# A change to a kernel

A Trainium2 kernel in Tile. Each change is traced through the code before it is run; then its result is given, and at the end why.

## The inputs

From the reference program:

~~~python
D_MODEL = 1024
BATCH = 1
SEQ = 512
DEPTH = 2
GRID_W = 64
CTX_LEN = 256
N_EVEN = (DEPTH + 1) // 2
N_ODD = DEPTH // 2
HEAD_DIM_A = 64
E_A = D_MODEL
HEADS_A = E_A // HEAD_DIM_A
E_B = D_MODEL
LORA_W = 64
LORA_A = 64
SHORT_CONV = 3
E_C = 2 * D_MODEL
CONF_CONV = 31
PROJ_EVEN = 4 * E_A + 4 * E_B
EVEN_SPLITS = [E_A, 2 * E_A, 3 * E_A, 4 * E_A, 4 * E_A + E_B, 4 * E_A + 2 * E_B, 4 * E_A + 3 * E_B]
RMS_EPS = 1e-6
LN_EPS = 1e-5
GN_EPS = 64e-5
kernel_name = "hybrid_rwkv7_shortconv_conformer_dit"
_drawn_inputs = setup_inputs
def setup_inputs(seed: int = 0) -> dict:
    key = jax.random.key(seed)
    ks = iter(jax.random.split(key, 40))
    nrm = lambda shape, s: jax.random.normal(next(ks), shape, jnp.float32) * s
    uni = lambda shape, lo, hi: jax.random.uniform(next(ks), shape, jnp.float32, lo, hi)
    D = D_MODEL
    return {
        "x": nrm((BATCH, SEQ, D), 1.0),
        "c": nrm((BATCH, D), 1.0),
        "ctx": nrm((BATCH, CTX_LEN, D), 1.0),
        "c_ctx": nrm((D,), 1.0),
        "mod_w": nrm((DEPTH, D, 3 * D), 0.5 * D ** -0.5),
        "mod_b": nrm((DEPTH, 3 * D), 0.01),
        "g_pre": 1.0 + nrm((DEPTH, D), 0.02),
        "g_post": 1.0 + nrm((DEPTH, D), 0.02),
        "ev_w_in": nrm((N_EVEN, D, PROJ_EVEN), D ** -0.5),
        "ev_w_out": nrm((N_EVEN, E_A + E_B, D), (E_A + E_B) ** -0.5),
        "ev_mu_rkv": uni((N_EVEN, 3, E_A), 0.0, 1.0),
        "ev_mu_wa": uni((N_EVEN, 2, D), 0.0, 1.0),
        "ev_w0": uni((N_EVEN, 2, E_A), -6.0, -0.5),
        "ev_w1": nrm((N_EVEN, 2, D, LORA_W), D ** -0.5),
        "ev_w2": nrm((N_EVEN, 2, LORA_W, E_A), 0.5 * LORA_W ** -0.5),
        "ev_a0": nrm((N_EVEN, 2, E_A), 0.1),
        "ev_a1": nrm((N_EVEN, 2, D, LORA_A), D ** -0.5),
        "ev_a2": nrm((N_EVEN, 2, LORA_A, E_A), 0.5 * LORA_A ** -0.5),
        "ev_k_k": 0.85 + nrm((N_EVEN, E_A), 0.05),
        "ev_k_a": 1.0 + nrm((N_EVEN, E_A), 0.05),
        "ev_r_k": nrm((N_EVEN, 2, HEADS_A, HEAD_DIM_A), 0.1),
        "ev_lnx_w": 1.0 + nrm((N_EVEN, E_A), 0.02),
        "ev_lnx_b": nrm((N_EVEN, E_A), 0.01),
        "ev_sc_w": nrm((N_EVEN, SHORT_CONV, E_B), SHORT_CONV ** -0.5),
        "od_w_in": nrm((N_ODD, D, 3 * E_C), D ** -0.5),
        "od_dw_w": nrm((N_ODD, CONF_CONV, E_C), CONF_CONV ** -0.5),
        "od_dw_b": nrm((N_ODD, E_C), 0.01),
        "od_ln_w": 1.0 + nrm((N_ODD, E_C), 0.02),
        "od_ln_b": nrm((N_ODD, E_C), 0.01),
        "od_w_out": nrm((N_ODD, E_C, D), E_C ** -0.5),
    }
def setup_inputs(seed=0):
    import zlib
    import numpy as np
    out = dict(_drawn_inputs(seed))
    spreads = {}
    factors = {'mod_b': 3.266,
     'g_pre': 3.867,
     'g_post': 6.965,
     'ev_mu_wa': 3.896,
     'ev_w1': 6.425,
     'ev_w2': 6.448,
     'ev_a0': 7.632,
     'ev_k_k': 22.088,
     'ev_k_a': 2.817,
     'ev_lnx_w': 200.0,
     'ev_lnx_b': 200.0,
     'od_dw_b': 8.0,
     'od_ln_w': 133.541,
     'od_ln_b': 200.0,
     'ctx': 3.237,
     'c_ctx': 7.036}
    for name, (base, spread) in spreads.items():
        noise = np.random.default_rng([zlib.crc32(name.encode()), seed]).standard_normal(out[name].shape)
        drawn = base * np.exp(spread * noise) if base else spread * noise
        out[name] = __import__('jax').numpy.asarray(drawn.astype(out[name].dtype))
    for name, factor in factors.items():
        out[name] = (out[name] * factor).astype(out[name].dtype)
    return out
~~~

## The kernel

This version passes the check below. Parts that the changes do not touch are left out, as marked.

~~~python
import math
from contextlib import ExitStack, nullcontext
import concourse.bass as bass
import concourse.tile as tile
from concourse import mybir
from concourse._compat import with_exitstack
F32 = mybir.dt.float32
F32R = mybir.dt.float32r
AF = mybir.ActivationFunctionType
ALU = mybir.AluOpType
PSUM = bass.MemoryType.PSUM
DRAM = bass.MemoryType.DRAM
P = 128
D = 1024
KT = 8
SEQ = 512
CTX = 256
TOK = CTX + SEQ
NPAIR = 8
CH = 64
NCTX = CTX // CH
NLAT = SEQ // CH
NCH = NCTX + NLAT
EC = 2048
NDFT = 79
NPROD = 119
LIGHT_AFTER = ((0, None, 0), (None, 1, 4))
HEAVY_AFTER = ((3, None, 3, 2), (5, None, None, None))
CONV_AFTER = (0, 2, 7, 6)
PA_ORDER = ((0, 1), (1, 0), (1, 1), (0, 0))
HEAVY = ("ANB", "ANBV")
STAGE = ("KLSMVHvF", "OPLSMHF", "OSPLMHFC")
FILL_R = (0, 0, 2, 3, 4, 4, 4, 4)
FILL_Z = (0, 1, 1, 1, 3, 3, 3, 3)
ZR = (slice(0, 64), slice(64, 128))
KAPPA = math.exp(-0.5)
RMS_EPS = 1e-6
LN_EPS = 1e-5
GN_EPS = 64e-5
COLS = ([("c", 8), ("c_ctx", 8)],
# ... lines 41 to 45 left out
def kernel_body(ctx: ExitStack, tc: tile.TileContext, I: dict, out: bass.AP):
    nc = tc.nc
    V, S, G, T = nc.vector, nc.scalar, nc.gpsimd, nc.tensor
    def mm(o, lhsT, rhs, start, stop):
        env["pe"] = T.matmul(o, lhsT, rhs, start=start, stop=stop)
        return env["pe"]
    def mm3(o, ah, al, bh, bl, start, stop, go=mm):
        go(o, ah, bh, start, False)
        go(o, ah, bl, False, False)
        go(o, al, bh, False, stop)
    cp = ctx.enter_context(tc.tile_pool(name="cp", bufs=1))
    dp = ctx.enter_context(tc.tile_pool(name="dp", bufs=1, space=DRAM))
    def const(name, shape, dt=F32):
        return cp.tile(shape, dt, tag=name, name=name)
    ident = const("ident", [P, P])
    epsr = const("epsr", [P, 4])
    G.memset(epsr[:, 0:1], RMS_EPS)
# ... lines 63 to 65 left out
    G.memset(ones, 1.0)
    nc.sync.dma_start(ident, I["ident"])
    colsrc = {
        "g_pre0": I["g_pre"][0], "mod_b0": I["mod_b"][0], "c": I["c"][0], "c_ctx": I["c_ctx"],
# ... lines 70 to 80 left out
        for nm, n in grp:
            colpos[nm] = (gi, off, n)
            off += n
    def col(nm, j, n=1):
        gi, off, _ = colpos[nm]
        return colt[gi][:, off + j : off + j + n]
# ... lines 87 to 93 left out
    ysp = dp.tile([16, P, SEQ], F32, tag="ysp", name="ysp")
    psp = dp.tile([NPAIR, 4, P, SEQ], F32, tag="psp", name="psp")
    x1d = dp.tile([4, P, D], F32, tag="x1d", name="x1d")
    h0d = dp.tile([NPAIR, P, P], F32, tag="h0d", name="h0d")
    dwd = dp.tile([NPROD, EC], F32, tag="dwd", name="dwd")
    gvd = dp.tile([2, D], F32, tag="gvd", name="gvd")
    ps = ctx.enter_context(tc.tile_pool(name="ps", bufs=1, space=PSUM))
    w_in = I["ev_w_in"][0]
    wo = I["ev_w_out"][0]
    ORDER = list(range(8, 16)) + list(range(8))
    env = {"lo": V, "first": False}
    def bank(name, tag):
        return ps.tile([P, 512], F32, tag=tag, name=name, bufs=2 if tag in ("at", "zo") else 1)
    def hilo(src, raw, hi, lo, eng=nc.sync):
        if eng:
            eng.dma_start(raw if len(src.shape) == 2 else raw.rearrange("p (k c) -> p k c", c=src.shape[2]), src)
        else:
            raw = src
        S.copy(hi, raw)
        env["lo"].tensor_tensor(out=lo, in0=raw, in1=hi, op=ALU.subtract)
        return hi, lo
    def outproj(m0, tags, ks, held, early=lambda k: (None, None, None), between={}):
        acc = [[bank(f"o{m0 + m}{n}", tags[2 * m + n]) for n in range(2)] for m in range(2)]
        for k in ks:
            y, yr, ws = early(k)
            if y is None:
                y = op.tile([P, 512], F32R, tag="y", name=f"y{m0}_{k}", bufs=4)
# ... lines 121 to 123 left out
            else:
                if yr is None:
                    yr = op.tile([P, 256], F32, tag="yr", name=f"yr{m0}_{k}", bufs=4)
                hilo(ysp[k, :, m0 * P : m0 * P + 2 * P], yr, yh, yl)
            if k not in held:
                if ws is None:
                    ws = [op.tile([P, D], F32, tag="wr", name=f"wr{m0}_{k}", bufs=3)] + [
                        op.tile([P, D], F32R, tag="w", name=f"w{x}{m0}_{k}", bufs=6) for x in "hl"]
# ... lines 132 to 139 left out
                between[k]()
        return acc
    l0, rs = ExitStack(), ExitStack()
    flip = {"mm": 0, "at": 0}
    I32 = mybir.dt.int32
    RMAGIC = float(0x5F3759DF - (1 << 22) - (1 << 31))
    def ps_mm(name):
        flip["mm"] ^= 1
        return ps.tile([P, 512], F32, tag=f"mm{flip['mm']}", name=name)
    def ps_at(name):
        return ps.tile([P, 512], F32, tag="at", name=name, bufs=2)
    cvp = l0.enter_context(tc.tile_pool(name="cvp", bufs=1, reuse_waits="tile"))
    hlp = rs.enter_context(tc.tile_pool(name="hlp", bufs=1, reuse_waits="tile", side="right"))
    wp = rs.enter_context(tc.tile_pool(name="wp", bufs=2, reuse_waits="tile", side="right"))
    wk = l0.enter_context(tc.tile_pool(name="wk", bufs=1, reuse_waits="tile"))
    NBUF = {"tmp": 3, "bon": 3, "AR": 6, "BK": 2, "BKt": 4, "UV": 2, "E": 2, "PC0": 4, "PC1": 4, "rnq": 2,
            "H": 2}
    SIZE = {"AR": D, "BK": 1536, "BKt": D, "UV": 2 * D, "O": 768, "X": D, "E": 4 * D, "P": 528, "H": 256, "HP": 256,
            "h0": 256, "PC0": 8, "PC1": 8, "rnq": 48, "xtmp": 144}
    def w(tag, name, dt=F32):
        return wk.tile([P, SIZE.get(tag, 512)], dt, tag=tag, name=name, bufs=NBUF.get(tag, 1))
    def ch3(t, x=CH):
        return t.rearrange("p (c x) -> p c x", x=x)
    def small(name, shape):
        return cvp.tile(shape, F32, tag=name, name=name)
# ... lines 165 to 168 left out
    maskE = small("maskE", [P, 3, P])
    scm = small("scm", [P, NLAT * 66])
    sg = small("sg", [P, NLAT, 66])
    cx = small("cx", [P, NLAT, 66])
    Nt = small("Nt", [P, 16, 32])
    ss6 = small("ss6", [P, 16])
    mwB = [cvp.tile([P, SEQ], F32, tag=f"{t}{z}", name=f"mwb{t}{z}") for t in ("tanhl", "xal") for z in range(2)]
    lorl = []
    class Rows:
        def __init__(self, tiles):
            self.tiles = tiles
        def __getitem__(self, key):
            p, kt, c = key
            return self.tiles[kt // 4][p, kt % 4, c]
    hlat = tuple(Rows([hlp.tile([P, 4, SEQ], F32R, tag=t + "0", name=t + "0")]) for t in ("hlh", "hll"))
    mwH = [hlp.tile([P, 4, SEQ], F32, tag=t + "1", name="mw" + t) for t in ("hlh", "hll")]
    hlp.tile([P, 8], F32, tag="pad", name="padh")
# ... lines 186 to 189 left out
    uhs = [ps.tile([P, 512], F32, tag=f"uh{i}", name=f"uh{i}") for i in range(2)]
    half = {}
    def hc(nmh, j):
        return hcol[:, half[nmh] + j : half[nmh] + j + 1]
    def start():
        def rows(gi, eng):
            rw = w(("P", "k_", "v_", "r_")[gi], f"rows{gi}")
            n_all = 0
            for nm, n in COLS[gi]:
                src = colsrc[nm]
                while len(src.shape) > 1:
                    src = src.rearrange("a b -> (a b)" if len(src.shape) == 2 else "a b c -> (a b c)")
                eng.dma_start(rw[n_all : n_all + n, 0:P], src.rearrange("(a b) -> a b", b=P))
                n_all += n
            return rw, n_all
        def turn(gi, rw, n_all):
            pt = ps_at(f"rowsT{gi}")
            T.transpose(pt[:, :n_all], rw[:n_all, 0:P], ident[:n_all, :n_all])
            V.tensor_copy(colt[gi], pt[:, :n_all])
        turn(0, *rows(0, nc.scalar))
        S.activation(s2[:, :, 0], col("c", 0, 8), AF.Silu)
        S.activation(s2[:, :, 1], col("c_ctx", 0, 8), AF.Silu)
        dft = w("xtmp", "dft")[:31, :NPROD]
        tokt = [w("AR", f"tok{j}") for j in range(6)]
        for j in range(6):
            nc.sync.dma_start(tokt[j], I["ctx"][0, j * P : (j + 1) * P, :] if j < 2 else
                              I["x"][0, (j - 2) * P : (j - 1) * P, :])
        uvt = [w("UV", f"uvt{k}") for k in range(2)]
        mws = [E1[:, D * q : D * q + D] for q in range(4)] + [w("X", "mw4"), uvt[1][:, D : 2 * D], uvt[0][:, D : 2 * D]]
        mws = [t.rearrange("p (s c) -> p s c", s=2) for t in mws]
# ... lines 220 to 229 left out
        for n in range(4):
            ns = slice(n * 512, n * 512 + 512)
            dww = w("lwh", "dww3") if n == 3 else cvp.tile([P, SEQ], F32, tag=("cg", "yb", "gz")[n], name=f"dww{n}")
            nc.gpsimd.dma_start(dww[:31], I["od_dw_w"][0, :, ns])
            pw = ps_mm(f"pwh{n}") if n % 2 else uhs[n // 2]
            mm(pw[:NPROD], dft, dww[:31], True, True)
            wh = w(("kk", "kd", "a", "lwl")[n], f"wh{n}")
            with tc.issue_after(sq_.ins):
# ... lines 238 to 241 left out
        def mod_half(a, homes):
            mp = ps.tile([P, 512], F32, tag="zo", name=f"mp{a}", bufs=2)
            V.memset(mp, 0.0)
            mps = []
            for i in range(4):
                for kt in (2 * i, 2 * i + 1):
                    env["last"] = nc.sync.dma_start(mws[homes[kt]], mods[kt * P : (kt + 1) * P, :, a])
                go = pinned()
                for q in (2, 3, 0, 1):
                    kt = 2 * i + q // 2
                    with tc.high_priority() if q != 2 else nullcontext():
                        mp_ = go(mp[32 * q : 32 * q + 2, :], s2[:, kt, :], mws[homes[kt]][:, q % 2], i == 0, i == 3)
                mps.append(mp_.ins)
            return mp, mps
        def mod_cols(a, mp):
# ... lines 257 to 259 left out
            mt = ps.tile([P, 512], F32, tag="zo", name=f"mt{a}", bufs=2)
# ... lines 261 to 272 left out
        def turned(a, mps):
            for kt in range(4 * a, 4 * a + 4):
                for i, (j0, nj, o0) in enumerate(((0, 2, 1), (2, 4, 259))):
                    pt = ps_mm(f"xt{kt}{i}") if kt % 2 else uhs[i]
                    with tc.issue_after(mps[kt // 2]):
                        for j in range(nj):
                            T.transpose(pt[:, j * P : (j + 1) * P], tokt[j0 + j][:, kt * P : (kt + 1) * P], ident)
                    (V.tensor_copy if i else S.copy)(hp[kt][:, o0 : o0 + nj * P], pt[:, : nj * P])
        def made(a):
            for kt in range(4 * a, 4 * a + 4):
                for (z, n, d0) in ((1, CTX, 1), (0, SEQ, 259)):
                    hv = hp[kt][:, d0 : d0 + n]
                    dh_, dl_ = (hch, hcl) if z else hlat
                    S.activation(dh_[:, kt, :], hv, AF.Identity, scale=gsc0[:, kt, z : z + 1], bias=modc0[:, kt, z : z + 1])
                    if z == 0 and kt % 2:
                        S.activation(hv, hv, AF.Identity, scale=gsc0[:, kt, z : z + 1], bias=modc0[:, kt, z : z + 1])
                    else:
                        V.tensor_scalar(out=hv, in0=hv, scalar1=gsc0[:, kt, z : z + 1],
                                        scalar2=modc0[:, kt, z : z + 1], op0=ALU.mult, op1=ALU.add)
                    V.tensor_tensor(out=dl_[:, kt, :], in0=hv, in1=dh_[:, kt, :], op=ALU.subtract)
# ... lines 293 to 308 left out
        for h, t in zip(hlat, ("hlh", "hll")):
            h.tiles.append(hlp.tile([P, 4, SEQ], F32R, tag=t + "1", name=t + "1"))
        made(1)
        first_w["spectra"] = whs, mps[-1]
        V.tensor_scalar(out=omu, in0=col("mu_rkv", 0, 24), scalar1=-1.0, scalar2=1.0, op0=ALU.mult, op1=ALU.add)
        V.tensor_scalar(out=hmu, in0=col("mu_rkv", 0, 24), scalar1=0.5, scalar2=None, op0=ALU.mult)
        V.tensor_scalar(out=owa, in0=col("mu_wa", 0, 16), scalar1=-1.0, scalar2=1.0, op0=ALU.mult, op1=ALU.add)
        V.tensor_scalar(out=hwa, in0=col("mu_wa", 0, 16), scalar1=0.5, scalar2=None, op0=ALU.mult)
        V.tensor_scalar(out=hka, in0=col("k_a", 0, 8), scalar1=0.5, scalar2=None, op0=ALU.mult)
        V.tensor_scalar(out=oka, in0=hka, scalar1=-1.0, scalar2=1.0, op0=ALU.mult, op1=ALU.add)
# ... lines 319 to 337 left out
    def lora(hp, w1, between):
        pwl, pal = (ps.tile([P, 512], F32, tag="zo", name=n, bufs=2) for n in ("pwl", "pal"))
# ... lines 340 to 354 left out
        lorl.extend([cvp.tile([P, SEQ], F32R, tag=f"{t}{z}", name=f"{t}{z}") for z in range(2)] for t in ("tanhl", "xal"))
# ... lines 356 to 365 left out
    def lo_for(nm):
        env["lo"] = V
    def w_half(src, name):
        raw = wp.tile([P, 512], F32, tag="wr", name="wr" + name, bufs=2)
        hi, lo = (wp.tile([P, 512], F32R, tag="w" + x, name=f"w{x}{name}", bufs=3) for x in "hl")
        with tc.high_priority() if env["first"] else nullcontext():
            return hilo(src, raw, hi, lo)
    def early_w(cb, raw):
        res = []
        for b in range(2):
            t = w("AR", f"wk1{b}", F32R)
            src = w_in[512 * b : 512 * b + 512, cb * P : (cb + 1) * P].rearrange("(k p) c -> p k c", p=P)
            res.append(hilo(src, raw[:, 512 * b : 512 * b + 512], t[:, 0:512], t[:, 512:1024]))
        return res
    def load_w(cb, name):
        lo_for(name)
        src = w_in[:, cb * P : (cb + 1) * P].rearrange("(k p) c -> p k c", p=P)
        return [w_half(src[:, 4 * b : 4 * b + 4, :], f"{name}{b}") for b in range(2)]
    def proj(wt, o, h):
        for kt in range(KT):
            ks = slice(kt % 4 * P, kt % 4 * P + P)
            wh, wl = wt[kt // 4]
            mm3(o, wh[:, ks], wl[:, ks], h[0][:, kt, :], h[1][:, kt, :], kt == 0, kt == KT - 1)
    def shifted(pl, res, p, which):
        j, n = which * 8 + p, pl.shape[1]
        S.activation(res, pl, AF.Copy, scale=omu[:, j : j + 1])
        V.scalar_tensor_tensor(out=res[:, 1:n], in0=pl[:, 0 : n - 1], scalar=hmu[:, j : j + 1],
                               in1=res[:, 1:n], op0=ALU.mult, op1=ALU.add)
        V.scalar_tensor_tensor(out=res[:, 0 : n - 1], in0=pl[:, 1:n], scalar=hmu[:, j : j + 1],
                               in1=res[:, 0 : n - 1], op0=ALU.mult, op1=ALU.add)
    def project(p, which, rc=None, between=None):
        nm = "rkv"[which] + str(p)
# ... lines 398 to 408 left out
        rl = cvp.tile([P, SEQ], F32, tag=tag, name="l" + nm)
        shifted(pl, rl, p, which)
        nc.gpsimd.dma_start(psp[p, which], rl)
    def state(lat, x):
        ps_ = [x] if lat else [2 * x, 2 * x + 1]
        m = SEQ // len(ps_)
        return {"lat": lat, "nm": ("l" if lat else "c") + str(x), "p": x,
                "parts": [(p, slice(j * m, (j + 1) * m)) for j, p in enumerate(ps_)]}
    def prep_ctx(b, between=None, st=None, kinds=(1, 2), inner=None, js=(0, 1)):
        st = st or state(False, b)
        for which in kinds:
            nm = "rkv"[which]
            if nm not in st:
                st[nm] = w("r_" if which == 1 and b % 2 else nm + "_", nm + st["nm"])
            for p, cs in [st["parts"][j] for j in js]:
                project(p, which, st[nm][:, cs], inner)
                if between:
                    between()
        return st
    def prep_lat(p):
        st = state(True, p)
        st["H"] = w("h0", f"h0_{p}")[:, 0:P].rearrange("p (z x) -> p z x", z=2)
        for which in (1, 2, 0):
            t = w("rkv"[which] + "_", "rkv"[which] + st["nm"])
            nc.gpsimd.dma_start(t, psp[p, which])
            st["rkv"[which]] = t
        nc.gpsimd.dma_start(st["H"], h0d[p].rearrange("p (z x) -> p z x", z=2))
        return st
    def anchored(st, i):
        es = ExitStack()
        if st is not None and i is not None:
            for x in st["anc"][min(i, len(st["anc"]) - 1)]:
                es.enter_context(tc.issue_after(x))
        return es
    def rsqrt(y, hx, u):
        V.tensor_scalar(out=y.bitcast(I32), in0=hx.bitcast(I32), scalar1=-0.5, scalar2=RMAGIC, op0=ALU.mult, op1=ALU.add)
        for _ in range(3):
            V.tensor_tensor(out=u, in0=y, in1=y, op=ALU.mult)
            V.tensor_tensor(out=u, in0=u, in1=hx, op=ALU.mult)
            V.scalar_tensor_tensor(out=y, in0=u, scalar=1.5, in1=y, op0=ALU.subtract, op1=ALU.mult)
    def light(st, an=None, mid=None):
        la = LIGHT_AFTER[an is not None and an["lat"]]
        with anchored(an, la[0]):
            light0(st)
        for z in range(2):
            with anchored(an, la[z + 1]):
                lightz(st, z)
            if z == 0 and mid:
                mid()
    def light0(st):
        lat, nm, parts = st["lat"], st["nm"], st["parts"]
# ... lines 460 to 477 left out
        def low_(i, z, name):
            pl = ps_at(name)
            if lat:
                mm(pl, lwh[:, i, z, :], lorl[i][z], True, False)
                mm(pl, lwl[:, i, z, :], lorl[i][z], False, True)
            else:
                rows = slice(64 * z, 64 * z + 64)
                for lw, (_, cs) in zip(lws, parts):
                    mm(pl[:, cs], lw[rows, i, :], lorc[i][rows, :], True, True)
            return pl
        sq = w("tmp", "sq" + nm)
        for p, cs in parts:
# ... lines 490 to 496 left out
        V.tensor_scalar(out=hx, in0=ct.rearrange("p (a b) -> p a b", b=32)[:, :, 0], scalar1=1e-24, scalar2=0.5,
                        op0=ALU.max, op1=ALU.mult)
# ... lines 499 to 502 left out
        for p, cs in parts:
# ... lines 504 to 509 left out
    bufs = {}
    def buf(tag, st, z=0):
        key = (tag, st["lat"], st["p"] % 2, z)
        if key not in bufs:
            if tag == "E" and not st["lat"]:
                t = E1[:, st["p"] % 2 * 2 * D : st["p"] % 2 * 2 * D + 2 * D]
            else:
                t = w(tag, "%s%d%d%d" % key)
            bufs[key] = t.rearrange("p (h q x) -> p h q x", h=2, q=16) if tag == "E" else ch3(t, P)
        return bufs[key]
    def lightz(st, z):
        lat, nm, parts, low, kk = (st[x] for x in ("lat", "nm", "parts", "low", "kk"))
# ... lines 522 to 524 left out
        for p, cs in parts:
# ... lines 526 to 531 left out
        for p, cs in parts:
# ... lines 533 to 539 left out
        S.activation(cumf, cumf, AF.Exp, scale=-0.5 * KAPPA)
        PC = w(f"PC{z}", f"PC{nm}{z}")
# ... lines 542 to 544 left out
        for p, cs in parts:
            S.activation(kd[:, cs], a[:, cs], AF.Identity, scale=hka[:, p : p + 1], bias=oka[:, p : p + 1])
        V.tensor_tensor(out=kd, in0=kd, in1=k_, op=ALU.mult)
# ... lines 548 to 555 left out
        V.scalar_tensor_tensor(out=a, in0=a, scalar=1.0, in1=kk, op0=ALU.add, op1=ALU.mult)
        AR = ch3(w("AR", f"AR{nm}{z}"), P)
        BK = ch3(w("BK", f"BK{nm}{z}"), 3 * CH)
# ... lines 559 to 565 left out
        else:
            V.scalar_tensor_tensor(out=AR[:, :, 0:CH], in0=kka, scalar=-1.0, in1=Pr[:, :, 0:CH],
                                   op0=ALU.mult, op1=ALU.mult)
            Pi = Pr[:, :, 1:65]
            V.tensor_tensor(out=AR[:, :, CH:], in0=ch3(r_), in1=Pi[:, :, ::-1] if z else Pi, op=ALU.mult)
        V.scalar_tensor_tensor(out=BK[:, :, ZR[1]], in0=ba, scalar=0.5, in1=iPr, op0=ALU.mult, op1=ALU.mult)
        V.tensor_tensor(out=BK[:, :, ZR[0]], in0=kdc, in1=iPr[:, :, ::-1] if z else iPr, op=ALU.mult)
        S.copy(BK[ZR[1], :, P:], BK[ZR[1], :, ZR[0]])
        st["AR"].append(AR)
        st["BK"].append(BK)
    def pinned(behind=()):
        prev = []
        def go(o, lhsT, rhs, start=True, stop=True, op=mm):
            e = op(o, lhsT, rhs, start, stop)
            if not prev:
                for x in behind:
                    tc.add_manual_dep(e.ins, x.ins.name,
                                      mybir.DependencyInfo(mybir.DependencyClass.Sync, mybir.DependencyReason.DATA),
                                      reason="both banks free")
            if prev:
                tc.add_manual_dep(e.ins, prev[-1].name,
                                  mybir.DependencyInfo(mybir.DependencyClass.NoSync, mybir.DependencyReason.DATA),
                                  reason="written order")
            prev[:] = [e.ins]
            return e
        return go
    def tr(o, a, idn, start, stop):
        return T.transpose(o, a, idn)
    def kb(BK, h, c):
        return BK[ZR[h], c, h * CH : h * CH + P]
    def heavy(st, an=None):
        ha = (None,) * 4 if an is None else HEAVY_AFTER[an["lat"]]
        lat, nm = st["lat"], st["nm"]
        UV = buf("UV", st)
        E = buf("E", st)
        st["UV"], st["E"], st["BKt"] = UV, E, [buf("BKt", st, z) for z in range(2)]
        def pa():
            for gi, (z, g) in enumerate(PA_ORDER if lat else ((0, 0), (1, 0))):
                with anchored(an, ha[gi if lat else 2 * gi]):
                    AR, BK = st["AR"][z], st["BK"][z]
                    m, x = (4, P) if lat else (8, CH)
                    c0 = m * g
                    pas = [ch3(ps_at(f"pa{nm}{z}{g}{h}"), x) for h in range(2)]
                    go = pinned(st["ev"] if lat else ())
                    st["ev"] = []
                    for c in range(m):
                        for h in (1, 0):
                            go(pas[h][:, c, :], kb(BK, h, c0 + c), AR[ZR[h], c0 + c, 0:x])
                    for h in range(2):
                        st["ev"].append(V.tensor_tensor(
                            out=E[:, h, z * NLAT + c0 : z * NLAT + c0 + m, :], in0=pas[h],
                            in1=maskE[:, z * (1 + h) : z * (1 + h) + 1, 0:x].to_broadcast([P, m, x]), op=ALU.mult))
        def pb():
            for z in range(2):
                pbs = [ch3(ps_at(f"pb{nm}{z}{h}")) for h in range(2)]
                go = pinned(st["ev"] if lat else ())
                st["ev"] = []
                for c in range(NLAT):
                    for h in (1, 0):
                        go(pbs[h][:, c, :], kb(st["BK"][z], h, c), ident[ZR[h], ZR[h]], op=tr)
                for h in range(2):
                    st["ev"].append(S.copy(st["BKt"][z][:, :, ZR[h]], pbs[h]))
        def nt():
            for h in range(2):
                for b in range(2):
                    rs = slice(64 * (1 - h) + 32 * b, 64 * (1 - h) + 32 * b + 32)
                    S.copy(Nt[rs], E[rs, h, :, 32 * b : 32 * b + 32])
        def pv():
            pv, v_ = ch3(ps_at(f"pv{nm}")), st["v"]
            for c in range(NLAT):
                for h in range(2):
                    mm(pv[ZR[h], c, :], v_[ZR[h], c * CH : (c + 1) * CH], ctr[ZR[h], ZR[h]], True, True)
            for z in range(2):
                for h in range(2):
                    src = pv[ZR[h]].rearrange("p (j c) x -> p j c x", j=2)
                    dst = UV[ZR[h], z * NLAT : (z + 1) * NLAT, ZR[h]].rearrange("p (j c) x -> p j c x", j=2)
                    S.copy(dst, src if lat or not z else src[:, :, ::-1, :])
        def po():
            if lat:
                bon = st["bon"]
                pb = ps_at("pbon" + nm)
                mm(pb, blk, bon, True, True)
                V.scalar_tensor_tensor(out=bon, in0=pb, scalar=0.5, in1=st["v"], op0=ALU.mult, op1=ALU.mult)
        st["po"], st["pv"] = po, pv
        for x in HEAVY[lat]:
            {"A": pa, "B": pb, "N": nt, "V": pv, "O": po}[x]()
    def solve(st):
        nm, E = st["nm"], st["E"]
        Xt = w("X", "X" + nm)
        X = Xt.rearrange("p (a b) -> p a b", b=32)
        Yt = w("Y", "Y" + nm)
        Y = Yt.rearrange("p (a b) -> p a b", b=16)
# ... lines 658 to 669 left out
    def merge(st):
        nm, E, Y = st["nm"], st["E"], st["Y"]
# ... lines 672 to 675 left out
            for b in range(2):
                rs = slice(64 * z + 32 * b, 64 * z + 32 * b + 32)
                (V.tensor_copy if b else S.copy)(E[rs, 1 - z, :, 32 * b : 32 * b + 32], R1[rs])
        pg = px = uhs[1]
        top = [slice(64 * z, 64 * z + 32) for z in range(2)]
        low = [slice(64 * z + 32, 64 * z + 64) for z in range(2)]
        for q in range(16):
            for z in range(2):
                mm(pg[low[z], q * 32 : q * 32 + 32], E[top[z], 1 - z, q, 32:64], R2[top[z], q, :],
                   True, True)
        for z in range(2):
            (V.tensor_copy if z else S.copy)(Gs[low[z]], ch3(pg[low[z]], 32))
        for q in range(16):
            for z in range(2):
                mm(px[top[z], q * 32 : q * 32 + 32], Gs[low[z], q, :], R1[low[z], q, :], True, True)
        for z in range(2):
            (V.tensor_copy if z else S.copy)(E[top[z], 1 - z, :, 32:64], ch3(px[top[z]], 32))
    cmm = pinned()
    def chain_ctx(st, i):
        UV, E, BKt, AR, PC = (st[x] for x in ("UV", "E", "BKt", "AR", "PC"))
        nm, b, uh, H = st["nm"], st["p"], uhs[0], st.get("H")
        def four(t):
            return t[:, 0:256].rearrange("p (k x) -> p k x", x=CH)
        Hn = four(w("H", f"H{nm}_{i}"))
        st["H"] = Hn
        zo = ps.tile([P, 512], F32, tag="zo", name=f"zo{nm}_{i}", bufs=2)
        kzh = [(2 * z + j, z, 4 * j + (3 - i if z else i), h) for j in range(2) for z in range(2) for h in range(2)]
        zz, uz, u4 = four(zo), four(zo[:, 256:512]), four(uh)
        if i:
            for k, z, c, h in kzh[::-1]:
                cmm(zz[ZR[1 - h], k, :], AR[z][ZR[h], c, 0:CH], H[ZR[h], k, :], k == 3, False)
        for k, z, c, h in kzh:
            e_ = cmm(zz[ZR[1 - h], k, :], E[ZR[h], h, z * NLAT + c, :], UV[ZR[h], 4 * k + i, ZR[h]],
                     not i and k == 0, k == 3)
        Zs = four(cx.rearrange("p c x -> p (c x)"))
        S.copy(Zs, zz)
        for k, z, c, h in kzh:
            cmm(uz[ZR[1 - h], k, :], E[ZR[1 - h], h, z * NLAT + c, :], Zs[ZR[1 - h], k, :])
        for h in range(2):
            u_ = S.copy(UV[ZR[1 - h], i::4, ZR[h]], uz[ZR[1 - h]])
        for k, z, c, h in kzh[::-1]:
            cmm(u4[ZR[h], k, :], BKt[z][:, c, ZR[h]], UV[:, 4 * k + i, ZR[h]])
        def pc(k, i):
            return PC[k // 2][:, 4 * (1 - k % 2 if k // 2 else k % 2) + i :][:, 0:1]
        for k in range(4):
            if i == 0:
                h_ = V.tensor_scalar(out=Hn[:, k, :], in0=u4[:, k, :], scalar1=pc(k, i), scalar2=None, op0=ALU.mult)
            else:
                h_ = V.scalar_tensor_tensor(out=Hn[:, k, :], in0=u4[:, k, :], scalar=pc(k, i),
                                            in1=st["HP"][:, k, :], op0=ALU.mult, op1=ALU.add)
        st.setdefault("anc", []).append([e_.ins, u_.ins, h_.ins])
        if i == NCTX - 1:
            for j in range(2):
                nc.sync.dma_start(h0d[2 * b + j].rearrange("p (z x) -> p z x", z=2), Hn[:, j::2, :])
        else:
            st["HP"] = four(w("HP", f"HP{nm}_{i}"))
            for k in range(4):
                S.activation(st["HP"][:, k, :], Hn[:, k, :], AF.Copy, scale=pc(k, i + 1))
    def scale_H(st, H, i):
        t = w("HP", f"HP{st['nm']}_{i}")[:, 0:P].rearrange("p (z x) -> p z x", z=2)
        for z in range(2):
            S.activation(t[:, z, :], H[:, z, :], AF.Copy, scale=st["PC"][z][:, i : i + 1])
        return t
    def chain_lat(st, i):
        nm, p = st["nm"], st["p"]
        UV, E, BKt, AR, PC = st["UV"], st["E"], st["BKt"], st["AR"], st["PC"]
        uh, nch = ch3(uhs[0]), NLAT
        if i == 0:
            st["HP"] = scale_H(st, st["H"], 0)
            st["O"] = ch3(w("O", f"O{nm}"))
        H, HP = st["H"], st["HP"]
        cs = (i, nch - 1 - i)
        O = st["O"]
        zo = ps.tile([P, 4, CH], F32, tag="zo", name=f"zo{nm}_{i}", bufs=2)
        hz = [(h, z) for z in range(2) for h in range(2)]
        oc = (2, 3) if i < nch // 2 else (3, 2)
        for h, z in hz[::-1]:
            m0_ = cmm(zo[ZR[1 - h], z, :], AR[z][ZR[h], cs[z], 0:CH], H[ZR[h], z, :], z == 1, False)
        st.setdefault("anchor", []).append(m0_.ins)
        for h, z in hz:
            cmm(zo[ZR[1 - h], z, :], E[ZR[h], h, z * nch + cs[z], 0:CH], UV[ZR[h], z * nch + cs[z], ZR[h]],
                False, z == 1)
        Zs = O[:, 8 + 2 * (i % 2) : 10 + 2 * (i % 2), :]
        S.copy(Zs, zo[:, 0:2, :])
        for h, z in hz:
            cmm(uh[ZR[1 - h], z, :], E[ZR[1 - h], h, z * nch + cs[z], 0:CH], Zs[ZR[1 - h], z, :])
        for h, z in hz:
            cmm(zo[ZR[1 - h], oc[z], :], AR[z][ZR[h], cs[z], CH:], H[ZR[h], z, :], z == 0, False)
        for h in range(2):
            u_ = S.copy(UV[ZR[1 - h], i : 2 * nch - i : 2 * nch - 1 - 2 * i, ZR[h]], uh[ZR[1 - h], 0:2, :])
        h_ = None
        if i < nch - 1:
            for h, z in hz[::-1]:
                cmm(uh[ZR[h], 2 + z, :], BKt[z][:, cs[z], ZR[h]], UV[:, z * nch + cs[z], ZR[h]])
            Hn = w("H", f"H{nm}_{i}")[:, 0:P].rearrange("p (z x) -> p z x", z=2)
            for z in range(2):
                h_ = V.scalar_tensor_tensor(out=Hn[:, z, :], in0=uh[:, 2 + z, :],
                                            scalar=PC[z][:, i : i + 1], in1=HP[:, z, :], op0=ALU.mult, op1=ALU.add)
            st["H"] = Hn
            if i < nch - 2:
                st["HP"] = scale_H(st, Hn, i + 1)
        st.setdefault("anc", []).append([x.ins for x in (m0_, u_, h_) if x is not None])
        for h, z in hz:
            cmm(zo[ZR[1 - h], oc[z], :], E[:, h, z * nch + cs[z], CH:], UV[:, z * nch + cs[z], ZR[h]],
                False, z == 1)
        if i < nch // 2:
            S.copy(O[:, i : nch - i : nch - 1 - 2 * i, :], zo[:, 2:4, :])
        else:
            o = O[:, nch - 1 - i : i + 1 : 2 * i + 1 - nch, :]
            V.tensor_tensor(out=o, in0=zo[:, 2:4, :], in1=o, op=ALU.add)
    def gate(p, cb, nm):
        wt = load_w(cb + p, f"{nm}{p}")
        pz = ps_mm(f"p{nm}{p}")
        proj(wt, pz, hlat)
        g = cvp.tile([P, SEQ], F32, tag="gz", name=f"g{nm}{p}")
        S.activation(g, pz, AF.Tanh, scale=0.5)
        V.scalar_tensor_tensor(out=g, in0=g, scalar=1.0, in1=pz, op0=ALU.add, op1=ALU.mult)
        return g
    def finish(st):
        p, Osb = st["p"], st["O"]
        O3 = Osb[:, 0:8, :]
        sq = w("tmp", f"osq{p}")
        rw = wk.tile([P, 32], F32, tag="orq", name=f"orq{p}")
        S.activation(ch3(sq), O3, AF.Square)
        V.tensor_reduce(rw[:, 0:8], ch3(sq), mybir.AxisListType.X, ALU.add)
        V.tensor_scalar(out=rw[:, 0:8], in0=rw[:, 0:8], scalar1=0.5 / CH, scalar2=0.5 * GN_EPS, op0=ALU.mult, op1=ALU.add)
        rsqrt(rw[:, 8:16], rw[:, 0:8], rw[:, 16:24])
        V.tensor_tensor(out=O3, in0=O3, in1=rw[:, 8:16].unsqueeze(2).to_broadcast([P, 8, CH]), op=ALU.mult)
        po = ps.tile([P, 512], F32, tag="zo", name=f"po{p}", bufs=2)
        go = pinned()
        for c in range(NLAT):
            for h in range(2):
                go(po[ZR[h], c * CH : (c + 1) * CH], O3[ZR[1 - h], c, :], ident[ZR[1 - h], ZR[1 - h]])
        gz = w("tmp", f"gz{p}")
        nc.gpsimd.dma_start(gz, psp[p, 3])
        oT = st["bon"]
        V.scalar_tensor_tensor(out=oT, in0=po, scalar=hc("lnx_w", p), in1=oT, op0=ALU.mult, op1=ALU.add)
        V.scalar_tensor_tensor(out=oT, in0=oT, scalar=hc("lnx_b", p), in1=gz, op0=ALU.add, op1=ALU.mult)
        nc.gpsimd.dma_start(ysp[p], oT)
    def fill(p):
        project(p, 0)
        gz = gate(p, 24, "za")
        nc.gpsimd.dma_start(psp[p, 3], gz)
    def after(anchor):
        return tc.issue_after(anchor) if anchor is not None else nullcontext()
    def conv_branch(p, an=None):
        anchors = [None if an is None or x is None else an[x] for x in ((0, 2, 4, 6) if p == 7 else CONV_AFTER)]
# ... lines 823 to 826 left out
        cg = cvp.tile([P, SEQ], F32, tag="cg", name=f"cg{p}")
        S.copy(cg, pcg)
        with after(anchors[1]):
            wt = load_w(48 + p, f"xb{p}")
            pxb = ps_mm(f"pxb{p}")
            proj(wt, pxb, hlat)
        V.tensor_tensor(out=cx[:, :, 1:65], in0=ch3(pxb), in1=ch3(cg), op=ALU.mult)
        yb = cvp.tile([P, SEQ], F32, tag="yb", name=f"yb{p}")
        S.activation(ch3(yb), cx[:, :, 0:64], AF.Copy, scale=hc("sc_w", p))
        for j in (1, 2):
            V.scalar_tensor_tensor(out=ch3(yb), in0=cx[:, :, j : j + 64], scalar=hc("sc_w", 8 * j + p),
                                   in1=ch3(yb), op0=ALU.mult, op1=ALU.add)
        with after(anchors[2]):
            wt = load_w(32 + p, f"bg{p}")
            pbg = ps_mm(f"pbg{p}")
            proj(wt, pbg, hlat)
        V.tensor_tensor(out=yb, in0=pbg, in1=yb, op=ALU.mult)
        with after(anchors[3]):
            gz = gate(p, 56, "zb")
        V.tensor_tensor(out=yb, in0=yb, in1=gz, op=ALU.mult)
# ... lines 847 to 855 left out
    def home(g, q):
        if g % 2:
            return mws[q]
        return mwB[q] if g < 8 else E1[:, 2 * D + 512 * q : 2 * D + 512 * q + 512]
    def rest():
        n = mv["n"]
        mv["n"] += 1
        if n:
            g = n - 1
            half_, kt = g // 8, g % 8
            if kt == 0:
                mv["acc"] = uhs[0] if half_ == 0 else ps.tile([P, 512], F32, tag="zo", name="mpb", bufs=2)
                V.memset(mv["acc"], 0.0)
            go = pinned()
            qs = (3, 2, 1, 0) if g % 2 else (0, 1, 2, 3)
            with tc.issue_after(env["pe"].ins):
                for q in qs:
                    with tc.high_priority() if q != qs[0] else nullcontext():
                        go(mv["acc"][32 * q : 32 * q + 2, :], s2[:, kt, :], home(g, q), kt == 0, kt == KT - 1)
            if kt == KT - 1:
                rested(half_, mv["acc"])
# ... lines 877 to 886 left out
    def rested(half_, acc):
        row = w("HP", f"mrow{half_}")
        mt = ps_at(f"mr{half_}")
        for b in range(2):
            S.copy(row, acc[:, 256 * b : 256 * b + 256])
            for j in range(2):
                T.transpose(mt[:, (2 * b + j) * P : (2 * b + j + 1) * P], row[:, j * P : (j + 1) * P], ident)
        src = mt.rearrange("p (j q x) -> p q j x", j=4, q=4)[:, :, :, 0]
        for dst, u0, n, bias in (((gate0, 0, 2, col("mod_b0", 16, 8)), (modc1[:, 0:8], 2, 2, col("mod_b1", 0, 8)))
# ... lines 896 to 900 left out
    def fills(x):
        for p in range(8):
            if FILL_R[p] == x:
                project(p, 0)
            if FILL_Z[p] == x:
                gz = gate(p, 24, "za")
                nc.gpsimd.dma_start(psp[p, 3], gz)
    sts = [prep_ctx(0, rest)]
    whs, behind = first_w["spectra"]
    with tc.issue_after(behind):
        for ns, wh in whs:
            d_ = nc.gpsimd.dma_start(dwd[0 : NPROD - 1, ns], wh[: NPROD - 1])
            tc.add_manual_dep(d_.ins, behind.name,
# ... lines 914 to 917 left out
    env["first"] = True
    light(sts[0], mid=lambda: sts.append(prep_ctx(1, rest, kinds=(1,), inner=rest, js=(0,))))
    prep_ctx(1, rest, st=sts[1], kinds=(1,), inner=rest, js=(1,))
    heavy(sts[0])
    sts[0]["pv"]()
    solve(sts[0])
    prep_ctx(1, rest, st=sts[1], kinds=(2,), inner=rest)
# ... lines 925 to 930 left out
    for s in range(12):
        st = sts[s]
# ... lines 933 to 942 left out
        for x in STAGE[(s >= 2) + (s >= 4)]:
# ... lines 944 to 966 left out
            elif x == "C":
                conv_branch(s - 3, st["anchor"])
                if s == 10:
                    rs.close()
                    op = rs.enter_context(tc.tile_pool(name="op", bufs=1, reuse_waits="tile", side="right"))
# ... lines 972 to 1007 left out
    op.tile([P, 8], F32, tag="pad", name="pado")
    l0.close()
    with ExitStack() as l1:
        lp = l1.enter_context(tc.tile_pool(name="lp", bufs=1, reuse_waits="tile"))
        BUFS = {"wz": 4, "wa": 10, "wb": 10, "pt": 2, "xr": 8, "a": 4, "pr": 4, "raw": 3}
        def lt(tag, name, dt=F32):
            return (lq if tag in ("xr", "pr") else lp).tile([P, 512 if tag in ("a", "pr") else D], dt, tag=tag, name=name,
                                                            bufs=BUFS[tag])
        def split(src, name, tag):
            raw = lt("raw", name + "r")
            return hilo(src, raw, *(lt(tag, name + x, F32R) for x in "hl"))
        def big(name, shape, dt=F32):
            return lp.tile(shape, dt, tag=name, name=name)
        def dense(name):
            flip["mm"] = (flip["mm"] + 1) % 4
            return bank(name, ("mm0", "mm1", "uh0", "uh1")[flip["mm"]])
        def rstd(ssq, eps):
            r_ = S.activation(ssq[:, 2:3], ssq[:, 2:3], AF.Sqrt, bias=epsr[:, eps : eps + 1], scale=1.0 / D)
            V.reciprocal(ssq[:, 3:4], ssq[:, 2:3])
            return r_
        def gate_rows(layer):
            g = lq.tile([P, D], F32, tag="gg", name="gg1") if layer else lt("wz", "gg0")
            nc.gpsimd.dma_start(g, gvd[layer].unsqueeze(0).to_broadcast([P, D]))
            return g
        def post(m, pss, gg):
            xr = lt("wz", f"x{m}")
            nc.gpsimd.dma_start(xr, I["x"][0, m * P : (m + 1) * P, :])
            ssq = lp.tile([P, 4], F32, tag="ssq", name=f"ssqa{m}", bufs=4)
            t = lp.tile([P, D], F32, tag="pt", name=f"pta{m}", bufs=2)
# ... lines 1037 to 1047 left out
        def norm(m, x1):
            ssq = lp.tile([P, 4], F32, tag="ssq", name=f"ssqb{m}", bufs=4)
            xn = lp.tile([P, D], F32, tag="pt", name=f"xn{m}", bufs=2)
# ... lines 1051 to 1079 left out
        V.tensor_tensor(out=dfl, in0=dfw, in1=dfh, op=ALU.subtract)
        nc.gpsimd.dma_start(dbe, I["dbe"])
        nc.gpsimd.dma_start(dinv, I["dinv"])
        def rows(m):
            norm(m, post(m, acc0[m], gg))
# ... lines 1085 to 1092 left out
            def forward():
                px = [bank(f"px{n}{m}{s}", "zo") for s in range(2)]
                for s in range(2):
                    tp(px[s][:NPROD], dfh, ahl[s], True, False)
                for s in range(2):
                    tp(px[s][:NPROD], dfl, ahl[s], False, True)
                for s in range(2):
                    V.scalar_tensor_tensor(out=pr[s][:NPROD], in0=px[s][:NPROD], scalar=dbe[:, 0:1],
                                           in1=What[:, n * 512 : n * 512 + 512], op0=ALU.add, op1=ALU.mult)
            def back():
                pc = bank(f"pc{n}{m}", "at")
                for b in range(2):
                    bs = slice(256 * b, 256 * b + 256)
                    for s in range(2):
                        tp(pc[64 * s : 64 * s + 64, bs], dinv, pr[s][:NPROD, bs])
                cr = cres[m][n // 2][:, (n % 2) * 512 : (n % 2) * 512 + 512]
                S.copy(cr, pc)
                V.bn_stats(stats[:, m, n, :], cr)
# ... lines 1111 to 1114 left out
        def weights(n):
            for part, tag in ((1, "wa"), (0, "wb")):
                for kt in range(0, KT, 2):
                    c0 = part * EC + n * 512
                    src = w1_in[kt * P : (kt + 2) * P, c0 : c0 + 512].rearrange("(a p) c -> p a c", p=P)
                    w = split(src, f"wc{n}{part}{kt}", tag)
                    for q in range(2):
                        ws[part, kt + q] = [t[:, q * 512 : q * 512 + 512] for t in w]
        def products(n, m):
            ms = slice(m * P, (m + 1) * P)
            pp = []
            for part in (1, 0):
                pu = dense(f"pu{n}{m}{part}")
                for kt in range(KT):
                    wh, wl = ws[part, kt]
                    mm3(pu, h1h[:, kt, ms], h1l[:, kt, ms], wh, wl, kt == 0, kt == KT - 1, mm if n + m < 2 else tp)
                pp.append(pu)
                if late:
                    late.pop(0)()
            return pp
        def gated(n, m, pp):
            a = lt("a", f"a{n}{m}")
            S.activation(a, pp[0], AF.Sigmoid)
            V.tensor_tensor(out=a, in0=pp[1], in1=a, op=ALU.mult)
            ah = lt("wz", f"ah{n}{m}", F32R)
            ahl = [ah[:, 512 * s : 512 * s + 512] for s in range(2)]
            for s in range(2):
                hr, lr = slice(64 * s, 64 * s + 64), slice(64 - 64 * s, 128 - 64 * s)
                S.copy(ahl[s][hr], a[hr])
                V.tensor_tensor(out=ahl[s][lr], in0=a[hr], in1=ahl[s][hr], op=ALU.subtract)
            return ahl
# ... lines 1146 to 1154 left out
        lq = rs.enter_context(tc.tile_pool(name="lq", bufs=1, reuse_waits="tile", side="right"))
        What = lq.tile([NPROD, EC], F32, tag="What", name="What")
# ... lines 1157 to 1167 left out
        for m in range(4):
            mv = lp.tile([P, 4], F32, tag="mv", name=f"mv{m}", bufs=2)
# ... lines 1170 to 1204 left out
        lq.tile([P, 8], F32, tag="pad", name="padq")
# ... lines 1206 to 1208 left out
        ssqs = [lp.tile([P, 4], F32, tag="ssq", name=f"ssqc{m}", bufs=4) for m in range(4)]
        svs = [lp.tile([P, 2, 512], F32, tag="pt", name=f"sv{q}", bufs=2) for q in range(2)]
        KEEP = 4
        for n in range(2):
            sl = slice(n * 512, n * 512 + 512)
            acc = [dense(f"f{n}{m}") if n == 0 else bank(f"f{n}{m}", ("at", "zo")[m // 2]) for m in range(4)]
            wf = {}
            def go(j, m):
                yh, yl = ys[j]
                ms = slice(m * P, (m + 1) * P)
                wh, wl = (t[:, (j % 2) * 512 : (j % 2) * 512 + 512] for t in wf[j // 2])
                mm3(acc[m], yh[:, ms], yl[:, ms], wh, wl, j == 0, j == 15)
# ... lines 1221 to 1247 left out
def _consts():
    import numpy as np
    f = np.float32
    ident = np.eye(P, dtype=f)
# ... lines 1252 to 1257 left out
    for h in range(2):
        k, b = (slice(64 * x, 64 * x + 64) for x in (h, 1 - h))
        m[:, h, 0, :64] = np.tile(i < j, (2, 1))
        m[:, h, 0, 64:] = np.tile(i <= j, (2, 1))
# ... lines 1262 to 1295 left out
_INS = ["x", "c", "ctx", "c_ctx", "mod_w", "mod_b", "g_pre", "g_post", "ev_w_in", "ev_w_out", "ev_mu_rkv",
        "ev_mu_wa", "ev_w0", "ev_w1", "ev_w2", "ev_a0", "ev_a1", "ev_a2", "ev_k_k", "ev_k_a", "ev_r_k",
        "ev_lnx_w", "ev_lnx_b", "ev_sc_w", "od_w_in", "od_dw_w", "od_dw_b", "od_ln_w", "od_ln_b", "od_w_out"]
def kernel(**inputs):
# ... lines 1300 to 1308 left out
    for name, a in every.items():
        a = _np.ascontiguousarray(a)
        arrays[f"in_{name}_dram"] = a
        aps[name] = nc.dram_tensor(f"in_{name}_dram", a.shape, _mybir.dt.from_np(a.dtype), kind="ExternalInput").ap()
    out = nc.dram_tensor("out_0_dram", (1, SEQ, D), F32, kind="ExternalOutput").ap()
# ... lines 1314 to 1318 left out
~~~

## The check

Each version is built for the chip and then run in the instruction-level simulator with its race detector on. The run must end, and the outputs must be finite and agree with the reference within bounds. A version can fail by a data race, a semaphore race, a deadlock, NaN or inf, wrong values, a read of memory that it has not written, or a refusal by the build. The simulator fills memory that was never written with NaN and refuses most reads of bytes that still belong to an earlier tile. Tile gives a tile its slot at its first write; tiles of one tag take their slots in the order in which the code first writes them, while other ready work may be reordered; a deadlock over slots is found when the kernel is built.

## Change 1, to the kernel above

~~~diff
--- before.py
+++ after.py
@@ -140,12 +140,15 @@
                 between[k]()
         return acc
     l0, rs = ExitStack(), ExitStack()
-    flip = {"mm": 0, "at": 0}
+    flip = {"mm": 0, "at": 0, "zo": 0}
     I32 = mybir.dt.int32
     RMAGIC = float(0x5F3759DF - (1 << 22) - (1 << 31))
     def ps_mm(name):
         flip["mm"] ^= 1
         return ps.tile([P, 512], F32, tag=f"mm{flip['mm']}", name=name)
+    def ps_zo(name):
+        flip["zo"] = (flip["zo"] + 1) % 3
+        return ps.tile([P, 512], F32, tag="uh1" if flip["zo"] == 2 else "zo", name=name, bufs=1 if flip["zo"] == 2 else 2)
     def ps_at(name):
         return ps.tile([P, 512], F32, tag="at", name=name, bufs=2)
     cvp = l0.enter_context(tc.tile_pool(name="cvp", bufs=1, reuse_waits="tile"))
@@ -676,7 +679,7 @@
             for b in range(2):
                 rs = slice(64 * z + 32 * b, 64 * z + 32 * b + 32)
                 (V.tensor_copy if b else S.copy)(E[rs, 1 - z, :, 32 * b : 32 * b + 32], R1[rs])
-        pg = px = uhs[1]
+        pg = px = ps_zo("mg" + nm)
         top = [slice(64 * z, 64 * z + 32) for z in range(2)]
         low = [slice(64 * z + 32, 64 * z + 64) for z in range(2)]
         for q in range(16):
@@ -698,19 +701,28 @@
             return t[:, 0:256].rearrange("p (k x) -> p k x", x=CH)
         Hn = four(w("H", f"H{nm}_{i}"))
         st["H"] = Hn
-        zo = ps.tile([P, 512], F32, tag="zo", name=f"zo{nm}_{i}", bufs=2)
-        kzh = [(2 * z + j, z, 4 * j + (3 - i if z else i), h) for j in range(2) for z in range(2) for h in range(2)]
+        def at(i):
+            return [(2 * z + j, z, 4 * j + (3 - i if z else i), h) for j in range(2) for z in range(2) for h in range(2)]
+        def values(i):
+            st["zo"] = zo = ps_zo(f"zo{nm}_{i}")
+            return [(lambda k=k, z=z, c=c, h=h: cmm(four(zo)[ZR[1 - h], k, :], E[ZR[h], h, z * NLAT + c, :],
+                                                    UV[ZR[h], 4 * k + i, ZR[h]], k == 0, not i and k == 3))
+                    for k, z, c, h in at(i)]
+        if i == 0:
+            for go in values(0):
+                e_ = go()
+        zo, kzh = st["zo"], at(i)
         zz, uz, u4 = four(zo), four(zo[:, 256:512]), four(uh)
         if i:
             for k, z, c, h in kzh[::-1]:
-                cmm(zz[ZR[1 - h], k, :], AR[z][ZR[h], c, 0:CH], H[ZR[h], k, :], k == 3, False)
-        for k, z, c, h in kzh:
-            e_ = cmm(zz[ZR[1 - h], k, :], E[ZR[h], h, z * NLAT + c, :], UV[ZR[h], 4 * k + i, ZR[h]],
-                     not i and k == 0, k == 3)
+                e_ = cmm(zz[ZR[1 - h], k, :], AR[z][ZR[h], c, 0:CH], H[ZR[h], k, :], False, k == 0)
         Zs = four(cx.rearrange("p c x -> p (c x)"))
         S.copy(Zs, zz)
+        ahead = values(i + 1) if i < NCTX - 1 else []
         for k, z, c, h in kzh:
             cmm(uz[ZR[1 - h], k, :], E[ZR[1 - h], h, z * NLAT + c, :], Zs[ZR[1 - h], k, :])
+            if ahead:
+                ahead.pop(0)()
         for h in range(2):
             u_ = S.copy(UV[ZR[1 - h], i::4, ZR[h]], uz[ZR[1 - h]])
         for k, z, c, h in kzh[::-1]:
@@ -746,21 +758,29 @@
         H, HP = st["H"], st["HP"]
         cs = (i, nch - 1 - i)
         O = st["O"]
-        zo = ps.tile([P, 4, CH], F32, tag="zo", name=f"zo{nm}_{i}", bufs=2)
         hz = [(h, z) for z in range(2) for h in range(2)]
         oc = (2, 3) if i < nch // 2 else (3, 2)
-        for h, z in hz[::-1]:
-            m0_ = cmm(zo[ZR[1 - h], z, :], AR[z][ZR[h], cs[z], 0:CH], H[ZR[h], z, :], z == 1, False)
+        def values(i):
+            st["zo"] = zo = ch3(ps_zo(f"zo{nm}_{i}"))
+            cs = (i, nch - 1 - i)
+            return [(lambda h=h, z=z: cmm(zo[ZR[1 - h], z, :], E[ZR[h], h, z * nch + cs[z], 0:CH],
+                                          UV[ZR[h], z * nch + cs[z], ZR[h]], z == 0, False)) for h, z in hz]
+        if i == 0:
+            for go in values(0):
+                go()
+        zo, on = st["zo"], ch3(ps_zo(f"on{nm}_{i}"))
+        for z in (1, 0):
+            for h in range(2):
+                m0_ = cmm(zo[ZR[1 - h], z, :], AR[z][ZR[h], cs[z], 0:CH], H[ZR[h], z, :], False, z == 0)
+                cmm(on[ZR[1 - h], oc[z], :], AR[z][ZR[1 - h], cs[z], CH:], H[ZR[1 - h], z, :], z == 1, False)
         st.setdefault("anchor", []).append(m0_.ins)
-        for h, z in hz:
-            cmm(zo[ZR[1 - h], z, :], E[ZR[h], h, z * nch + cs[z], 0:CH], UV[ZR[h], z * nch + cs[z], ZR[h]],
-                False, z == 1)
         Zs = O[:, 8 + 2 * (i % 2) : 10 + 2 * (i % 2), :]
         S.copy(Zs, zo[:, 0:2, :])
+        ahead = values(i + 1) if i < nch - 1 else []
         for h, z in hz:
             cmm(uh[ZR[1 - h], z, :], E[ZR[1 - h], h, z * nch + cs[z], 0:CH], Zs[ZR[1 - h], z, :])
-        for h, z in hz:
-            cmm(zo[ZR[1 - h], oc[z], :], AR[z][ZR[h], cs[z], CH:], H[ZR[h], z, :], z == 0, False)
+            if ahead:
+                ahead.pop(0)()
         for h in range(2):
             u_ = S.copy(UV[ZR[1 - h], i : 2 * nch - i : 2 * nch - 1 - 2 * i, ZR[h]], uh[ZR[1 - h], 0:2, :])
         h_ = None
@@ -776,13 +796,12 @@
                 st["HP"] = scale_H(st, Hn, i + 1)
         st.setdefault("anc", []).append([x.ins for x in (m0_, u_, h_) if x is not None])
         for h, z in hz:
-            cmm(zo[ZR[1 - h], oc[z], :], E[:, h, z * nch + cs[z], CH:], UV[:, z * nch + cs[z], ZR[h]],
-                False, z == 1)
+            cmm(on[ZR[h], oc[z], :], E[:, h, z * nch + cs[z], CH:], UV[:, z * nch + cs[z], ZR[h]], False, z == 1)
         if i < nch // 2:
-            S.copy(O[:, i : nch - i : nch - 1 - 2 * i, :], zo[:, 2:4, :])
+            S.copy(O[:, i : nch - i : nch - 1 - 2 * i, :], on[:, 2:4, :])
         else:
             o = O[:, nch - 1 - i : i + 1 : 2 * i + 1 - nch, :]
-            V.tensor_tensor(out=o, in0=zo[:, 2:4, :], in1=o, op=ALU.add)
+            V.tensor_tensor(out=o, in0=on[:, 2:4, :], in1=o, op=ALU.add)
     def gate(p, cb, nm):
         wt = load_w(cb + p, f"{nm}{p}")
         pz = ps_mm(f"p{nm}{p}")
@@ -801,11 +820,11 @@
         V.tensor_scalar(out=rw[:, 0:8], in0=rw[:, 0:8], scalar1=0.5 / CH, scalar2=0.5 * GN_EPS, op0=ALU.mult, op1=ALU.add)
         rsqrt(rw[:, 8:16], rw[:, 0:8], rw[:, 16:24])
         V.tensor_tensor(out=O3, in0=O3, in1=rw[:, 8:16].unsqueeze(2).to_broadcast([P, 8, CH]), op=ALU.mult)
-        po = ps.tile([P, 512], F32, tag="zo", name=f"po{p}", bufs=2)
+        po = ps_zo(f"po{p}")
         go = pinned()
         for c in range(NLAT):
             for h in range(2):
-                go(po[ZR[h], c * CH : (c + 1) * CH], O3[ZR[1 - h], c, :], ident[ZR[1 - h], ZR[1 - h]])
+                go(po[ZR[h], c * CH : (c + 1) * CH], O3[ZR[h], c, :], ident[ZR[h], ZR[h]])
         gz = w("tmp", f"gz{p}")
         nc.gpsimd.dma_start(gz, psp[p, 3])
         oT = st["bon"]
~~~

### Trace

1. The diff, hunk by hunk.
- Hunk 1: adds `flip["zo"]` and `ps_zo`, a 3-step rotation. Values 1 and 0 give tag `zo` (bufs=2), value 2 gives tag `uh1` (bufs=1). All tiles are [P,512] F32 PSUM.
- Hunk 2 (`merge`): `pg = px` moves from `uhs[1]` to `ps_zo`.
- Hunk 3 (`chain_ctx`): `zo` comes from `ps_zo`. The E·UV products are issued first and one step ahead, interleaved with the `uz` matmuls; start and stop flags move.
- Hunk 4 (`chain_lat`): the same look-ahead, plus a new tile `on` holding columns 2:4. The AR·H output product uses `ZR[1 - h]` for both operands and output.
- Hunk 5: the last products write `on[ZR[h]]`; the evacuation reads `on`.
- Hunk 6 (`finish`): `po` comes from `ps_zo`; `O3` and `ident` are taken at `ZR[h]`.

2. Bank count. Tags: mm0, mm1, at×2, zo×2, uh0, uh1, which is 8 banks. `ps_zo` adds no tag and keeps `bufs` 2 for `zo` and 1 for `uh1`, so the total stays 8.

3. Does the original `uhs[1]` tile release its `uh1` slot? Printed uses are `pw = ... uhs[n // 2]` and `uhs[i]` in `turned`, both in `start`, and `merge`, which no longer uses it. `rest` uses `uhs[0]`. On the printed lines `uhs[1]` is dead after `start`. Parts of `solve`, `merge`, `lora`, `light0` and the stage loop are left out, so another use cannot be checked.

4. Rotation in `chain_ctx`. Take `merge` at flip 1 (zo). Then zo_0 is uh1, zo_1 is zo (flip 0), zo_2 is zo (1), zo_3 is uh1 (2). zo_i is first written during step i−1, while zo_{i−1} is still taking `uz` writes. At most two are live, and consecutive calls never both give `uh1`. zo_3 needs zo_0 released. Its last read is `S.copy(UV[...], uz[...])` in step 0, which precedes step 2. When two consecutive tiles are `zo`, both slots are used, and the tile before them is `uh1`. The stage order is left out, so interleaving with the `mpb` accumulator or another state's `merge` cannot be traced.

5. Rotation in `chain_lat`. Call order: zo_0, on_0, zo_1, on_1, ..., on_7. At the `uh` loop of step i, `on_i` is open (its last matmuls come at the step's end) and zo_{i+1} is first written. zo_i's last read is `S.copy(Zs, zo[:, 0:2, :])`, just before.
- Tags for zo_0, on_0, zo_1 = zo, uh1, zo: two `zo` tiles, and they fit.
- Next, on_1 = zo takes zo_0's slot, freed in step 0. zo_2 = uh1 needs on_0, read at the end of step 0.
- on_2 = zo needs zo_1's slot, freed by the step 1 `Zs` copy. zo_3 = zo needs on_1's slot, read at the end of step 1.
Every tile waits on the tile three calls back if a tag's slots are released in the order of first writes, and its readers come earlier in the code. No slot cycle arises within a chain.

6. Accumulation flags, `chain_ctx`. The order of `at(i)` is k = 0,0,2,2,1,1,3,3 with h = 0,1. `start` is `k == 0`: h=0 clears partitions 64:128 and h=1 clears 0:64, in a fresh bank. The Trainium skill, PSUM — Partial Sum Buffer, states that a start clears the written-bits of the whole bank on the quadrants written, and that a non-start write overwrites where the bit is clear. So k=2,1,3 overwrite, and the AR·H products with `False` add. The `uz` matmuls on zo_i start afresh after `S.copy(Zs, zz)`; they clear only zo_i's bits, while the look-ahead group sits in another bank. `UV[ZR[h], 4*k+i+1, ZR[h]]` was written by `pv`; the chain writes only `UV[ZR[1 - h], ..., ZR[h]]`. The sums are unchanged.

7. Accumulation flags, `chain_lat`. `values`: z=0 starts both halves, and z=1 overwrites cleared columns. AR·H then adds. `on`: z=1 starts `on[64:128]` (h=0) and `on[0:64]` (h=1); z=0 overwrites column `oc[0]`. The final products add. With h' = 1−h, `on[ZR[h']]` receives `AR[ZR[h']]·H[ZR[h']]` and `E[:, h']·UV[:, ., ZR[h']]`, the same head. `O` now holds head h on `ZR[h]`, and `finish` reads `O3[ZR[h]]`. `rw` is per partition, so the swap is consistent. The values agree.

8. Row tiles against banks. The same page states that TensorE writes from different row tiles must not reach one bank at the same time, and measures the collision per bank and quadrant. `cmm` and `go` chain with `DependencyClass.NoSync`, which is queue order only. Row tile means the operand half, A = 0:64 and B = 64:128. Output halves are L and U. In the old code, h=0 is A→U and h=1 is B→L within one bank, so one output half always takes one row tile until a semaphore wait intervenes (the `Zs` copy).

9. Head of `chain_lat` step i. Per z: h=0 gives A→zo.U, then B→on.U; h=1 gives B→zo.L, then A→on.L. In bank `zo`, U has row A both from `values` and from AR·H. In bank `on`, U has only B and L only A. Different rows meet only across banks or across halves.

10. The `uh` loop. h=0: operands on `ZR[1]`, so B→uh.U, then look-ahead A→zo_{i+1}.U. h=1: A→uh.L, then B→zo_{i+1}.L. These are different banks, each half with one row tile. `chain_ctx` has the same shape: B→zo_i.U (`uz`), A→zo_{i+1}.U. The earlier A→zo_i.U writes are separated from `uz` by the chain matmul → `S.copy(Zs, zz)` → matmul reading `Zs`, which uses semaphores.

11. Full-row products into `on`. `E[:, h, ...]` uses 128 rows into `on[ZR[h]]`, where 64-row writes landed at the step's head. They read `UV[:, ...]` written by `u_`. `u_` waits on the `uh` matmuls, which wait on `Zs`, which waits on `m0_`. The last `on` head write (z=0, h=1) follows the last `m0_`, but it precedes the `uh` matmuls. The Trainium skill, PSUM page, says matmuls complete in program order, so completion of the `uh` group covers it.

12. Bank reuse. on_{i+1} can reuse zo_i's bank, where U changes from row A to row B. The slot release depends on all accessors, including the ScalarE copy that waited on zo_i's matmuls. `finish`: `po.L` takes A and `po.U` takes B, one row tile per half. `merge` keeps its inner pattern on a fresh tile, all with start=True. `e_` is defined for i=0 by `e_ = go()` and for i>0 by the AR loop. The lambdas bind their own `zo`, `cs` and `i` per `values` call.

13. Weighing. Values, flags and row-tile placement hold on the printed lines, and the three-bank rotation fits within each chain. Open risks lie in unprinted code: a later `uhs[1]` use, or another `ps_zo` or `zo` tile placed between chain steps while zo_{i+1} is held, which could give a slot deadlock. The riskiest new access is the first write of zo_{i+1} with `on_i` open; `S.copy(Zs, zo[:, 0:2, :])` and the previous step's read of `on` free the slots before it. The forecast is a pass, with deadlock as the next most likely result.

Verdict before the run: it passes the check (chance of passing: 62 in 100).

### Result

The version passed the check. It also gave the right result on a Trainium2 chip.

## Why change 1 passed

A near version failed with a data race:

~~~text
PsumBankConflict: PSUM bank conflict (core 0): PE WRITE(zol0_0_5357) and the earlier PE WRITE(zol0_0_5357) both use PSUM bank 7, partitions 64-95, and nothing orders them: the earlier instruction is PE instruction #2508 and engine PE is only synchronized with PE instructions through #2463. PSUM collision: two Tensor Engine matmuls from different row tiles (stationary operands at SBUF partitions 0 and 64, tiling mode 64x64) write the same PSUM bank quadrant (partitions 64-127 and 64-127) without ordering. The PE array runs different row tiles of one tiling mode concurrently; on trn2 this is NRT error 1004 (PSUM_COLLISION) at 4 or more fp32 columns per matmul and silently wrong sums at 1-2 col [cut]
~~~

From that version to this one (the hunks that bear on the fault; 5 others are left out):

~~~diff
--- before.py
+++ after.py
@@ -147,4 +147,7 @@
         flip["mm"] ^= 1
         return ps.tile([P, 512], F32, tag=f"mm{flip['mm']}", name=name)
+    def ps_zo(name):
+        flip["zo"] = (flip["zo"] + 1) % 3
+        return ps.tile([P, 512], F32, tag="uh1" if flip["zo"] == 2 else "zo", name=name, bufs=1 if flip["zo"] == 2 else 2)
     def ps_at(name):
         return ps.tile([P, 512], F32, tag="at", name=name, bufs=2)
@@ -766,9 +769,9 @@
             for go in values(0):
                 go()
-        zo = st["zo"]
+        zo, on = st["zo"], ch3(ps_zo(f"on{nm}_{i}"))
         for z in (1, 0):
             for h in range(2):
                 m0_ = cmm(zo[ZR[1 - h], z, :], AR[z][ZR[h], cs[z], 0:CH], H[ZR[h], z, :], False, z == 0)
-                cmm(zo[ZR[1 - h], oc[z], :], AR[z][ZR[1 - h], cs[z], CH:], H[ZR[1 - h], z, :], False, False)
+                cmm(on[ZR[1 - h], oc[z], :], AR[z][ZR[1 - h], cs[z], CH:], H[ZR[1 - h], z, :], z == 1, False)
         st.setdefault("anchor", []).append(m0_.ins)
         Zs = O[:, 8 + 2 * (i % 2) : 10 + 2 * (i % 2), :]
@@ -794,10 +797,10 @@
         st.setdefault("anc", []).append([x.ins for x in (m0_, u_, h_) if x is not None])
         for h, z in hz:
-            cmm(zo[ZR[h], oc[z], :], E[:, h, z * nch + cs[z], CH:], UV[:, z * nch + cs[z], ZR[h]], False, z == 1)
+            cmm(on[ZR[h], oc[z], :], E[:, h, z * nch + cs[z], CH:], UV[:, z * nch + cs[z], ZR[h]], False, z == 1)
         if i < nch // 2:
-            S.copy(O[:, i : nch - i : nch - 1 - 2 * i, :], zo[:, 2:4, :])
+            S.copy(O[:, i : nch - i : nch - 1 - 2 * i, :], on[:, 2:4, :])
         else:
             o = O[:, nch - 1 - i : i + 1 : 2 * i + 1 - nch, :]
-            V.tensor_tensor(out=o, in0=zo[:, 2:4, :], in1=o, op=ALU.add)
+            V.tensor_tensor(out=o, in0=on[:, 2:4, :], in1=o, op=ALU.add)
     def gate(p, cb, nm):
         wt = load_w(cb + p, f"{nm}{p}")
~~~

The tightest place is the head of `chain_lat`, where each `(z, h)` issues two matmuls back to back through `cmm`, chained only by `DependencyClass.NoSync`. For h=0 the first takes operands at `ZR[0]` (partitions 0:64), the second at `ZR[1 - h]` (64:128), and both write output partitions 64:128.

The rule comes from the Trainium skill, PSUM — Partial Sum Buffer, and the message agrees: TensorE writes from different row tiles of one tiling mode must not reach one bank quadrant without ordering.

In the near version both wrote one tile, the second as `cmm(zo[ZR[1 - h], oc[z], :], AR[z][ZR[1 - h], ...`. The message reports two PE writes to `zol0_0_5357`, bank 7, stationary operands at partitions 0 and 64, output 64-127. That name fits `chain_lat` step 0; the pair is likely the first h=0 output product and a row-0 write into the same half just before it. Disjoint columns do not help.

The line `zo, on = st["zo"], ch3(ps_zo(f"on{nm}_{i}"))` gives the output product its own bank, so each half of each bank sees one 64-row tile at the head. Because `on` is fresh, `z == 1` now starts its group. `ps_zo` supplies the third bank from tag `uh1`. In the original kernel the output product used `ZR[h]` operands, the same row tile as its half of `zo`. The near version on a chip: not run.

The trace in hindsight. Step 9 decided it, with the rule from step 8: "In bank `on`, U has only B and L only A."

Step 5's "Every tile waits on the tile three calls back" stands on recount only if a tag's slots are released in the order of first writes. A `uh1` tile follows the previous `uh1` tile, three calls earlier. If slots are released in that order, a `zo` tile follows the `zo` tile two allocations of that tag earlier: in the order zo_0 (zo), on_0 (uh1), zo_1, on_1, zo_2 (uh1), on_2, that is also three calls back.

Steps 3 and 4 rested on left-out lines (`solve`, `merge`, `lora`, the stage loop). The pass settles both doubts for this build: no slot deadlock arose from a later `uhs[1]` use or an interleaved `zo` tile.

To carry over. When a change interleaves 64-row matmuls or swaps an operand from `ZR[h]` to `ZR[1 - h]`, list for each PSUM bank and output half which operand partitions write it. Two row tiles of tiling mode 64x64 into one half need separate banks, or a wait or an explicit drain between them; queue order and disjoint columns are not enough.
